# Transformer block: attention and convolution mixer, then routed mixture of experts

A Trainium2 kernel in raw Bass, and a series of changes to it. Each change is traced through the code, then its result is given.

After the mixer and the router, the kernel walks a list of expert passes that all engines step through with the same pass number q. PE multiplies gathered tokens by `w1_sb`, DVE and ACT form the gated activation, and PE multiplies by `w2_sb`. A row pass (128 slots) yields `ytok` through `down_rows` and `take_rows`, and a wider quad pass yields `yT`, `y_turned` and `y_quads` through `down`, `take_yT`, `turn_y` and `weigh_quads`. Pool gathers the next pass's tokens and adds results into `out` by indirect DMA, while sync loads the next weights and biases. Counting semaphores order everything: most rise by a fixed amount per pass (`added` rises by 16 or 128), and a branch that skips some work raises the matching counts with `sem_inc`.

## The inputs

The reference program's inputs, by name, type and shape:

~~~text
x: float32 [1, 1024, 1024]
norm1_g: float32 [1024]
w_in: float32 [1024, 1792]
conv_w: float32 [31, 512]
conv_b: float32 [512]
conv_ln_g: float32 [512]
conv_ln_b: float32 [512]
q_norm_g: float32 [64]
k_norm_g: float32 [64]
sinks: float32 [8]
w_out: float32 [1024, 1024]
norm2_g: float32 [1024]
router_w: float32 [1024, 32]
router_b: float32 [32]
w1: float32 [32, 1024, 2048]
b1: float32 [32, 2048]
w2: float32 [32, 1024, 1024]
b2: float32 [32, 1024]
~~~

## The kernel

This version passes the check below. Parts that the changes do not touch are left out, as marked.

~~~python
from contextlib import ExitStack
import numpy as np
import concourse.bass as bass
from concourse import mybir
P = 128
SEQ, D = 1024, 1024
NT = SEQ // P
KD = D // P
D_CONV, WIDTH = 512, 31
CT = D_CONV // P
PAD = WIDTH - 1
HD, NH, NKV = 64, 8, 2
GROUP = NH // NKV
QKV = NH * HD + 2 * NKV * HD
CHUNK = 64
WIN = 3 * CHUNK
NE, TOPK, FF = 32, 4, 1024
MT = FF // P
SLOTS = 256
WIDTHS = [128, 136, 144, 152, 176, 192, 256]
TQ = 64
QMAX = NE + SEQ * TOPK // SLOTS
QROW = D // 4 + NE
ROW = 4 * QROW
LIMIT, ALPHA, EPS = 7.0, 1.702, 1e-5
NEG = -1.0e30
HALF = 512
BANK_PAIRS = ((0, 2), (1, 3))
def hybrid_block(nc, x, norm1_g, w_in, conv_w, conv_b, conv_ln_g, conv_ln_b, q_norm_g, k_norm_g, sinks,
                 w_out, norm2_g, router_w, router_b, w1, b1, w2, b2, out):
    f32, bf16, i32, u32 = mybir.dt.float32, mybir.dt.bfloat16, mybir.dt.int32, mybir.dt.uint32
    ALU, ACT, AX = mybir.AluOpType, mybir.ActivationFunctionType, mybir.AxisListType
# ... lines 33 to 35 left out
    rows_d = nc.dram_tensor("token_rows", [SEQ, ROW], f32, kind="Internal").ap()
    quads_d = rows_d.rearrange("s (q c) -> (s q) c", q=4)
    out_quads = out2.rearrange("s (q c) -> (s q) c", q=4)
    with ExitStack() as ctx:
        ctx.enter_context(nc.allow_non_contiguous_dma(reason="small constants"))
        def sb(name, shape, dt=f32):
            return ctx.enter_context(nc.sbuf_tensor(name, shape, dt))
        def sem(name):
            return ctx.enter_context(nc.semaphore(name))
        KW = 256
# ... lines 46 to 77 left out
        S = part(9.5, NH, WIN)
# ... lines 79 to 180 left out
        def col(c):
            return cols[:, c:c + 1]
        bank = [ctx.enter_context(nc.psum_tensor(f"bank{b}", [P, HALF], f32)) for b in range(8)]
# ... lines 184 to 226 left out
        N_ROWS, N_SMALL = 10, 4
        ATTN = range(NT)
        EARLY, UNITS = 2, 2 * CT
        def unit_of(s):
            return EARLY + s if EARLY + s < UNITS else None
        block = ctx.enter_context(nc.Block())
        def store_rows(sp, t):
            sp.wait_ge(h_ready, t + 1)
            sp.dma_start(out2[t * P:(t + 1) * P, :], hb[:, t % 4, :]).then_inc(h_out[t % 4], 16)
            sp.wait_ge(gate_ready, t + 1)
            sp.dma_start(rows_d[t * P:(t + 1) * P, :], vrow[:, t % 2, :]).then_inc(row_out[t % 2], 16)
        def expert(w, e):
            return w[e] if isinstance(e, int) else w[ds(e, 1), :, :].rearrange("e a b -> (e a) b")
        def load_w1(sp, c, e):
            src = expert(w1, e)
            for side in range(2):
                lo = side * FF + c * HALF
                sp.dma_start(w1_sb[:, :, lo:lo + HALF],
                             src[:, lo:lo + HALF].rearrange("(k p) n -> p k n", p=P)).then_inc(w1_in[c], 16)
        def load_w2(sp, c, e):
            src = expert(w2, e)
            sp.dma_start(w2_sb[:, :, c * HALF:(c + 1) * HALF],
                         src[:, c * HALF:(c + 1) * HALF].rearrange("(k p) n -> p k n", p=P)).then_inc(w2_in[c], 16)
        def load_b2(sp, e):
            src = b2[e:e + 1, :] if isinstance(e, int) else b2[ds(e, 1), :]
            sp.dma_start(b2_rows, src.to_broadcast([P, D])).then_inc(b2_in, 16)
            sp.dma_start(b2c[:], src.rearrange("o (p d) -> (o p) d", d=KD)).then_inc(b2c_in, 16)
        @block.sync
        def _(sp):
            def rows(v, n):
                return v.rearrange("(r c) -> r c", r=n)
# ... lines 258 to 264 left out
            for dst, src in as_rows:
                sp.dma_start(dst, src).then_inc(rows_in, 16)
            for t in range(NT):
                sp.dma_start(xin[:, t, :], x2[t * P:(t + 1) * P, :]).then_inc(x_in[t], 16)
# ... lines 269 to 280 left out
            sp.wait_ge(conv_done, 2)
            sp.dma_start(g2_row, norm2_g.rearrange("(o n) -> o n", o=1).to_broadcast([P, D])).then_inc(g2_in, 16)
            for t in range(NT):
                if t >= 2:
# ... lines 285 to 303 left out
            load_b2(sp, 0)
            sp.wait_ge(tab_ready, 1)
            n_pass = sp.value_load(tabI[0:1, 3 * TQ:3 * TQ + 1], min_val=NE, max_val=QMAX)
            with sp.Fori(1, n_pass) as q:
                e = sp.value_load(tabI[0:1, ds(q, 1)], min_val=0, max_val=NE - 1)
                for c in range(2):
                    sp.wait_ge(hid_mm, q * MT + (4 * c + 4 - MT))
                    load_w1(sp, c, e)
                sp.wait_ge(y_mm, q * KD)
                for c in range(2):
                    load_w2(sp, c, e)
                sp.wait_ge(y_ready, q)
                load_b2(sp, e)
        def mixed_bank(t):
            return 6 if t == 0 else 2 * (t % 2)
        def older_bank(s):
            return 5 if s == NT - 1 else 2
        def o_bank(s):
            return 4 if s == NT - 1 else 3
        def gather_first(pool):
            pool.wait_ge(idx_ready, 1)
            pool.sem_inc(pool_past, 1)
            for h in range(2):
                pool.indirect_dma_start(out=gath[:, h, :], out_offset=None, in_=rows_d,
                                        in_offset=bass.IndirectOffsetOnAxis(ap=idx_next[:, h:h + 1], axis=0)
                                        ).then_inc(gath_in[h], 16)
        def gather_quads(pool, groups):
            pool.sem_inc(pool_past, 1)
            for g in groups:
                pool.indirect_dma_start(out=gath_q[:, g, :], out_offset=None, in_=quads_d,
                                        in_offset=bass.IndirectOffsetOnAxis(ap=idx_q[:, g:g + 1], axis=0)
                                        ).then_inc(quad_in, 16)
        def add_rows(pool):
            pool.sem_inc(pool_past, 1)
            pool.indirect_dma_start(out=out2, out_offset=bass.IndirectOffsetOnAxis(ap=idx_cur[:, 0:1], axis=0),
                                    in_=ytok, in_offset=None, compute_op=ALU.add).then_inc(added, 16)
        def add_quads(pool, groups):
            pool.sem_inc(pool_past, 1)
            for g in groups:
                pool.indirect_dma_start(out=out_quads,
                                        out_offset=bass.IndirectOffsetOnAxis(ap=idx_q_cur[:, g:g + 1], axis=0),
                                        in_=y_quads[:, g, :], in_offset=None, compute_op=ALU.add).then_inc(added, 16)
        @block.gpsimd
        def _(pool):
            own = [0]
            def link(ins):
                own[0] += 1
                ins.then_inc(pool_own, 1)
                pool.wait_ge(pool_own, own[0])
            def rsqrt_mean(dst, src, n, done):
                w = src.shape[-1]
                link(pool.tensor_scalar(src, src, 1.0 / n, EPS, ALU.mult, ALU.add))
                pool.tensor_tensor(dst, src, mhalf[:, 0:w], ALU.pow).then_inc(done, 1)
            link(pool.memset(ident[:], 0.0))
            link(pool.affine_select(out=ident[:], in_=ident[:], compare_op=ALU.not_equal, fill=1.0, base=0,
                                    pattern=[[-1, P]], channel_multiplier=1))
            pool.sem_inc(ident_ready, 1)
# ... lines 361 to 382 left out
            def glu(i):
                pool.wait_ge(glu_ev, 2 * (i + 1))
                c, h = divmod(i, 2)
                pool.tensor_tensor(zT[:, c, PAD + h * HALF:PAD + (h + 1) * HALF], sigb[:, i % 2, :],
                                   valb[:, i % 2, :], ALU.mult).then_inc(z_ready, 1)
            def qk_rsqrt(s):
                pool.wait_ge(hss, s + 1)
                if s >= 1:
                    pool.wait_ge(qn_ready, s)
                rsqrt_mean(rs[:, 1, 0:10], ss[:, 1, 0:10], HD, hrs)
# ... lines 393 to 421 left out
            with pool.Fori(0, n_pass) as q:
                pool.wait_ge(added, pool.snap(sent, min_val=32, max_val=32 + 128 * QMAX))
                pool.sem_inc(landed, 1)
                over = pool.value_load(tabI[0:1, ds(q + TQ, 1)])
                pool.wait_ge(idx_q_ready, q + 1)
                for i in range(4):
                    pool.wait_ge(hid_mm, q * 8 + 5 + i)
                    gather_quads(pool, (2 * i, 2 * i + 1))
                with pool.If(over < 1):
                    pool.wait_ge(y_ready, q + 1)
                    add_rows(pool)
                    pool.reg_add(sent, sent, 16)
                with pool.Else():
                    for i in range(4):
                        pool.wait_ge(quads_ready, q * 4 + (i + 2))
                        add_quads(pool, (2 * i, 2 * i + 1))
                    pool.reg_add(sent, sent, 128)
            pool.wait_ge(added, pool.snap(sent, min_val=32, max_val=32 + 128 * QMAX))
        def act_pass(a, q, over):
            q8 = a.snap(q * 8)
            q2 = a.snap(q * 2)
            def sigmoids():
                for m in range(MT):
                    a.wait_ge(g1_ready, q8 + m + 1)
                    a.wait_ge(sg_free, q8 + m + 1)
                    a.activation(sg[:, m % 2, :], g1[:, m % 2, :], ACT.Sigmoid, scale=ALPHA).then_inc(sg_ready, 1)
            def take_yT(d):
                if d == 0:
                    a.wait_ge(b2c_in, q * 16 + 16)
                    a.wait_ge(turned, q + 1)
                a.wait_ge(y_mm, q8 + d + 1)
                a.activation(yT[:, d, :], bank[2 + d % 2][:, 0:SLOTS], ACT.Identity, bias=b2c[:, d:d + 1]).then_inc(yT_ev, 1)
            def weigh_quads():
                a.wait_ge(cur_ready, q + 1)
                a.wait_ge(turned, q + 2)
                for g in range(8):
                    last = a.activation(y_quads[:, g, :].rearrange("p (i d) -> p d i", d=KD),
                                        y_turned[:, g, :].rearrange("p (d i) -> p d i", d=KD), ACT.Copy,
                                        scale=gate_q_cur[:, g:g + 1])
                    if g % 2 == 1:
                        last.then_inc(quads_ready, 1)
            def take_rows(b):
                a.wait_ge(yt_mm, q2 + b + 1)
                a.sem_inc(y_mm, KD // 2)
                if b == 0:
                    a.wait_ge(cur_ready, q + 1)
                a.activation(ytok[:, b * HALF:(b + 1) * HALF], bank[4 + b][:], ACT.Copy,
                             scale=gate_cur[:, 0:1]).then_inc(yt_ev, 1)
            with a.If(over < 1):
                sigmoids()
                a.sem_inc(yT_ev, KD)
                take_rows(0)
                take_rows(1)
                a.sem_inc(quads_ready, 4)
            with a.Else():
                sigmoids()
                a.sem_inc(yt_mm, 2)
                a.sem_inc(yt_ev, 2)
                for d in range(KD):
                    take_yT(d)
                weigh_quads()
        @block.scalar
        def _(a):
            own = [0]
            def link(ins):
                own[0] += 1
                ins.then_inc(act_own, 1)
                a.wait_ge(act_own, own[0])
            def rows(v, n):
                return v.rearrange("(r c) -> r c", r=n)
            small = [(rows_b1, b1.rearrange("e (m c) -> (e m) c", c=P).rearrange("(g r) c -> r g c", r=P)),
                     (rw[:], router_w.rearrange("(k p) e -> p k e", p=P)),
                     (sink[:], rows(sinks, 1).to_broadcast([P, NH])),
                     (rb[:], rows(router_b, 1).to_broadcast([P, NE]))]
            assert len(small) == N_SMALL
            def square_x(t):
                a.wait_ge(x_in[t], 16)
                if t >= 1:
                    a.wait_ge(xss, t)
                a.activation(sqx, xin[:, t, :], ACT.Square, accum_out=ss[:, 0, t:t + 1]).then_inc(xss, 1)
            def take_uT(g):
                h, k = divmod(g, KD)
                a.wait_ge(ut_mm, g + 1)
                a.activation(uT[:, k, h * HALF:(h + 1) * HALF], bank[6][:], ACT.Copy, scale=col(G1 + k)
                             ).then_inc(ut_act, 1)
            for t in range(6):
                square_x(t)
            for dst, src in small:
                a.dma_start(dst, src).then_inc(small_in, 16)
            a.wait_ge(cols_done, 1)
            take_uT(0)
# ... lines 513 to 515 left out
            for g in range(4, 2 * KD, 2):
                take_uT(g)
            def take_gate(i, src):
                if i >= 2:
                    a.wait_ge(z_ready, i - 1)
                a.activation(sigb[:, i % 2, :], src[:], ACT.Sigmoid).then_inc(glu_ev, 1)
            def take_val(i, src):
                a.activation(valb[:, i % 2, :], src[:], ACT.Copy).then_inc(glu_ev, 1)
            def tap_zero(i):
                c, h = divmod(i, 2)
                a.wait_ge(z_ready, i + 1)
                a.activation(cT[:, c, h * HALF:(h + 1) * HALF], zT[:, c, h * HALF:(h + 1) * HALF], ACT.Identity,
                             scale=col(CW + c * WIDTH), bias=col(CB + c)).then_inc(first_tap, 1)
# ... lines 529 to 533 left out
            def take_q(s):
                a.wait_ge(q_mm, s + 1)
                a.activation(qs[:, 0:HALF], bank[4][:], ACT.Copy)
                a.activation(sq[:, 0:HALF], bank[4][:], ACT.Square).then_inc(q_ev, 1)
            def take_kv(s):
                a.wait_ge(kv_mm, s + 1)
                if s >= 1:
                    a.wait_ge(qn_ready, s)
                a.activation(qs[:, HALF:HALF + P], bank[5][:, 0:P], ACT.Copy)
                a.activation(sq[:, HALF:HALF + P], bank[5][:, 0:P], ACT.Square)
                a.activation(vv[:, s, :], bank[5][:, P:2 * P], ACT.Copy).then_inc(kv_ev, 1)
            def take_qT(s):
                a.wait_ge(qt_mm, s + 1)
                a.activation(qT, bank[6][:].rearrange("p (j q) -> p j q", j=GROUP), ACT.Copy, scale=col(QG))
                a.activation(kT[:, CHUNK + s * P:CHUNK + (s + 1) * P], bank[7][:, 0:P], ACT.Copy, scale=col(KG)
                             ).then_inc(qt_ev, 1)
# ... lines 550 to 570 left out
            def normalize(s):
                a.wait_ge(e_ready, s + 1)
                a.wait_ge(rden_ready, s + 1)
                for h in range(NH):
                    p_ = prob[:, h, CHUNK:]
                    last = a.activation(p_, p_, ACT.Copy, scale=rden[:, h:h + 1])
                last.then_inc(p_ready, 1)
# ... lines 578 to 585 left out
            def take_o(s):
                a.wait_ge(o_mm, s + 1)
                a.activation(aT[:, :, s * P:(s + 1) * P], bank[o_bank(s)][:].rearrange("p (j q) -> p j q", j=GROUP), ACT.Copy
                             ).then_inc(o_ev, 1)
            def squares(h):
                if h == 1:
                    a.wait_ge(var_mm, 1)
                for c in range(CT):
                    a.wait_ge(cen_done, CT * h + c + 1)
                    a.activation(sqT[:, c, :], cT[:, c, h * HALF:(h + 1) * HALF], ACT.Square).then_inc(csq_done, 1)
            def swish(h):
                for c in range(CT):
                    a.wait_ge(cn_done, CT * h + c + 1)
                    src = cT[:, c, h * HALF:(h + 1) * HALF]
                    a.activation(src, src, ACT.Silu, bias=col(LB + c), scale=col(LG + c)).then_inc(mix_ready, 1)
            take_kv(0)
            take_q(0)
# ... lines 603 to 635 left out
            def h_square(t):
                a.wait_ge(h_ready, t + 1)
                if t >= 1:
                    a.wait_ge(h_sq, t)
                a.activation(hsq, hb[:, t % 4, :], ACT.Square, accum_out=ss[:, 2, t:t + 1]
                             ).then_inc(h_sq, 1)
            def take_vT(t, sides=(0, 1)):
                if t >= 1:
                    a.wait_ge(lt_mm, t)
                for b in sides:
                    a.wait_ge(vt_mm, 2 * t + b + 1)
                    a.activation(vT[:, 4 * b:4 * b + 4, :], bank[4 + b][:].rearrange("p (k q) -> p k q", k=4),
                                 ACT.Copy).then_inc(vt_ev, 1)
            def take_lT(t):
                a.wait_ge(lt_mm, t + 1)
                a.activation(lgT[:], bank[6][:, 0:P], ACT.Copy).then_inc(lt_ev, 1)
            def gate_exp(t):
                a.wait_ge(lg_neg, t + 1)
                a.activation(eg[:], lg[:], ACT.Exp, bias=gs[:, 0:1]).then_inc(eg_ready, 1)
# ... lines 655 to 694 left out
        OWN = 32
        def take_codes(v):
            return v.tensor_copy(idf[:], bank[6][:, 0:4])
        def take_idx(v, dst):
            codes = idf[:].rearrange("p (h c) -> p c h", c=2)
            return v.scalar_tensor_tensor(dst, codes[:, 0], float(P), codes[:, 1], ALU.mult, ALU.add)
        def dve_pass(v, q, e, e_next, prep, one_hots):
# ... lines 702 to 704 left out
            def link(ins):
                own[0] += 1
                ins.then_inc(dve_loop, 1)
                v.wait_ge(dve_loop, q32 + own[0])
            link(v.tensor_copy(b1c[:], b1T[:, ds(e * (2 * MT), 2 * MT)]))
            def hidden_a(m):
                r = m % 2
                if m >= 2:
                    v.wait_ge(act_ready, q8 + (m - 1))
                v.wait_ge(hid_mm, q8 + m + 1)
                v.tensor_scalar(g1[:, r, :], bank[r][:, 0:SLOTS], b1c[:, m:m + 1], LIMIT, ALU.add, ALU.min
                                ).then_inc(g1_ready, 1)
                v.tensor_scalar(l1[:, r, :], bank[r][:, SLOTS:], b1c[:, MT + m:MT + m + 1], LIMIT + 1.0,
                                ALU.add, ALU.min).then_inc(hid_free, 1)
            def hidden_b(m):
                r = m % 2
                v.wait_ge(sg_ready, q8 + m + 1)
                own[0] += 1
                v.tensor_tensor(tt[:, r, :], g1[:, r, :], sg[:, r, :], ALU.mult).then_inc(dve_loop, 1)
# ... lines 724 to 730 left out
            for m in range(1, MT):
                hidden_a(m)
                if m < MT - 1:
                    hidden_b(m - 1)
                if m == MT - 2:
                    hidden_b(m)
                if m == 2:
                    v.wait_ge(idx_mm, q + 2)
                    link(take_codes(v))
                    link(take_idx(v, idxf[:]))
                    link(v.tensor_copy(idx_pass[:], idx_next[:]))
                    v.tensor_copy(idx_next[:], idxf[:]).then_inc(idx_ready, 1)
                    v.tensor_tensor(spots[:], idxf[:].unsqueeze(2).to_broadcast([P, 2, 4]),
                                    quad[:].unsqueeze(1).to_broadcast([P, 2, 4]), ALU.mult).then_inc(spots_ready, 1)
                if m == 3:
                    v.wait_ge(spread_mm, q + 2)
                    link(v.tensor_copy(idx_q_pass[:], idx_q[:]))
                    v.tensor_scalar(idx_q[:], bank[6][:, 16:24], 4.0, quad_id[:], ALU.mult, ALU.add
                                    ).then_inc(idx_q_ready, 1)
                if m == 6:
                    v.wait_ge(landed, q + 1)
                    v.tensor_copy(idx_cur[:], idx_pass[:])
                    v.tensor_copy(idx_q_cur[:], idx_q_pass[:])
                    v.tensor_copy(gate_q_cur[:], gate_q_pass[:])
                    link(v.tensor_copy(gate_cur[:], gate_pass[:]))
                    v.sem_inc(cur_ready, 1)
            hidden_b(MT - 1)
            def turn_y(d):
                v.wait_ge(yT_ev, q8 + d + 3)
                return v.transpose(y_turned[:, :, d * 32:(d + 1) * 32], yT[:, d, :].rearrange("p (g r) -> p g r", r=32))
            v.wait_ge(quads_ready, q * 4 + 1)
            for d in range(KD // 2):
                turn_y(d)
            v.wait_ge(quad_in, q * 128 + 128)
            for g in range(8):
                ins = v.transpose(xT[:, :, g * 32:(g + 1) * 32], gath_q[:, g, 0:D // 4].rearrange("p (k r) -> p k r", k=KD))
                if g % 2 == 1:
                    ins.then_inc(xt_ev, 1)
            link(v.tensor_tensor(gsel[:], gath_q[:, :, ds(e_next + D // 4, 1)].rearrange("p (h g) o -> p h (g o)", h=2),
                                 quad[:].unsqueeze(1).to_broadcast([P, 2, 4]), ALU.mult))
            v.tensor_reduce(gate_pass[:], gsel[:], AX.X, ALU.add)
            link(v.tensor_copy(gate_q_pass[:], gath_q[:, :, ds(e_next + D // 4, 1)].rearrange("p g o -> p (g o)")))
            v.sem_inc(dve_loop, OWN - own[0])
            for d in range(KD // 2, KD):
                last = turn_y(d)
            last.then_inc(turned, 1)
            q16 = v.snap(q * 16 + 16)
            v.wait_ge(b2c_in, q16)
            v.wait_ge(b2_in, q16)
            for b in range(2):
                v.wait_ge(yt_ev, q * 2 + b + 1)
                y = ytok[:, b * HALF:(b + 1) * HALF]
                last = v.scalar_tensor_tensor(y, b2_rows[:, b * HALF:(b + 1) * HALF], gate_cur[:, 0:1], y,
                                              ALU.mult, ALU.add)
            last.then_inc(y_ready, 1)
        @block.vector
        def _(v):
            own = [0]
            def link(ins):
                own[0] += 1
                ins.then_inc(dve_own, 1)
                v.wait_ge(dve_own, own[0])
# ... lines 793 to 795 left out
            def norm_x(t):
                v.wait_ge(xrs, t + 1)
                v.tensor_scalar(xin[:, t, :], xin[:, t, :], rs[:, 0, t:t + 1], None, ALU.mult).then_inc(u_ready, 1)
            def take_uT(g):
                h, k = divmod(g, KD)
                v.wait_ge(ut_mm, g + 1)
                v.tensor_scalar(uT[:, k, h * HALF:(h + 1) * HALF], bank[7][:], col(G1 + k), None, ALU.mult
                                ).then_inc(ut_dve, 1)
# ... lines 804 to 811 left out
            v.wait_ge(ident_ready, 1)
            link(v.tensor_reduce(fold[:], ident[:].rearrange("p (g e) -> p e g", g=4), AX.X, ALU.add))
            v.tensor_copy(copies[:].rearrange("p (q e) -> p q e", q=4), fold[:].unsqueeze(1).to_broadcast([P, 4, NE])
                          ).then_inc(fold_ready, 1)
            link(v.tensor_reduce(quad[:], ident[:].rearrange("p (g e) -> p g e", g=4), AX.X, ALU.add))
            link(v.scalar_tensor_tensor(quad_id[:], quad[:, 2:3], 2.0, quad[:, 1:2], ALU.mult, ALU.add))
            link(v.scalar_tensor_tensor(quad_id[:], quad[:, 3:4], 3.0, quad_id[:], ALU.mult, ALU.add))
            v.wait_ge(consts, 1)
            v.wait_ge(fold_ready, 1)
# ... lines 821 to 828 left out
            b1v = b1T[:].rearrange("p (e s) -> p e s", e=NE)
            v.tensor_scalar_add(b1v[:, :, MT:], b1v[:, :, MT:], 1.0).then_inc(b1_done, 1)
            SPLIT = 16
            taps = [(0, 0, 1, j) for j in range(1, 1 + SPLIT)]
# ... lines 833 to 845 left out
            def some_taps(n, blocks):
                halves = 0
                while taps and halves < 2 * n and 2 * taps[0][0] + taps[0][2] <= blocks:
                    halves += taps[0][2] - taps[0][1]
                    tap(*taps.pop(0))
            def norm_qk(s, blocks):
# ... lines 852 to 862 left out
                v.tensor_tensor(qn[:, GROUP], qs[:, HALF:HALF + P].rearrange("p (g d) -> p g d", g=NKV),
                                r[:, NH:10].unsqueeze(2).to_broadcast([P, NKV, HD]), ALU.mult).then_inc(qn_ready, 1)
            def softmax_a(s):
                v.wait_ge(s_ev, 4 * s + 4)
                link(v.tensor_reduce(mx[:], S, AX.X, ALU.max))
                link(v.tensor_tensor(mx[:], mx[:], sink[:], ALU.max))
                v.tensor_scalar_mul(nmx[:], mx[:], -1.0)
                v.tensor_tensor(sd[:], sink[:], mx[:], ALU.subtract).then_inc(m_ready, 1)
            def softmax_b(s):
                v.wait_ge(e_ready, s + 1)
                link(v.tensor_tensor(den[:], den[:], es[:], ALU.add))
                v.reciprocal(rden[:], den[:]).then_inc(rden_ready, 1)
            def center(h):
                v.wait_ge(mean_mm, h + 1)
                for c in range(CT):
                    t_ = cT[:, c, h * HALF:(h + 1) * HALF]
                    v.tensor_tensor(t_, t_, bank[5][:], ALU.subtract).then_inc(cen_done, 1)
            def deviation(h):
                v.wait_ge(var_mm, h + 1)
                v.tensor_scalar_add(lnv[:, h, :], bank[4][:, 0:NT // 2], EPS).then_inc(lvar, 1)
            def rescale(h):
                v.wait_ge(ln_mm, h + 1)
                v.wait_ge(cen_done, CT * (h + 1))
                for c in range(CT):
                    t_ = cT[:, c, h * HALF:(h + 1) * HALF]
                    v.tensor_tensor(t_, t_, bank[4][:], ALU.mult).then_inc(cn_done, 1)
# ... lines 889 to 936 left out
            def route(t):
# ... lines 938 to 954 left out
                v.tensor_scalar(vrow[:, t % 2, :].rearrange("p (q c) -> p q c", q=4)[:, :, D // 4:],
                                gg[:].unsqueeze(1).to_broadcast([P, 4, NE]), gs[:, 2:3], None, ALU.mult).then_inc(gate_ready, 1)
            for t in range(NT - 1):
                residual(t)
# ... lines 959 to 980 left out
            def prep(ranks, base):
                return v.tensor_scalar(r8[:], ranks, base, None, ALU.subtract)
            def one_hots():
                for t in range(NT):
                    last = v.tensor_scalar(onehot[:, t, :], iota_s[:], r8[:, t:t + 1], None, ALU.is_equal)
                last.then_inc(oh_ready, 1)
# ... lines 987 to 989 left out
            link(take_codes(v))
            take_idx(v, idx_next[:]).then_inc(idx_ready, 1)
            ROUNDS = P // NE
            left, tier, circ, keys, hits = (cand[:, i, :] for i in range(5))
            EXPERT, BASE, OWN_KEY, OWN_CIRC, AT, RUN, WRAP, TIER, PACK = range(9)
            def t1(c):
                return tc[:, c:c + 1]
            link(v.tensor_tensor(left.rearrange("p (j e) -> p j e", j=ROUNDS), nE[:].unsqueeze(1).to_broadcast([P, ROUNDS, NE]),
                                 given[:].rearrange("p (j e) -> p j e", j=ROUNDS), ALU.subtract))
            link(v.tensor_scalar(tier, left, float(WIDTHS[0]), None, ALU.is_gt))
# ... lines 1000 to 1008 left out
            link(v.scalar_tensor_tensor(keys, circ, float(P), iota_c[:], ALU.mult, ALU.add))
            link(v.tensor_tensor(hits, keys, ident[:], ALU.mult))
            link(v.tensor_reduce(t1(OWN_KEY), hits, AX.X, ALU.add))
            v.tensor_scalar(t1(OWN_CIRC), t1(OWN_KEY), qcol[:], 1.0 / P, ALU.subtract, ALU.mult)
# ... lines 1013 to 1020 left out
            link(v.tensor_scalar(place[:], iota_c[:, 0:TQ], t1(AT), None, ALU.is_equal))
            for i, c in enumerate((EXPERT, TIER, PACK, BASE)):
                last = v.tensor_scalar(diag[:, i * TQ:(i + 1) * TQ], place[:], t1(c), None, ALU.mult)
            last.then_inc(diag_ready, 1)
            v.wait_ge(tab_mm, 1)
            v.tensor_copy(tabI[:, 0:3 * TQ], bank[1][:, 0:3 * TQ])
            v.tensor_copy(baseB[:], bank[1][:, 3 * TQ:4 * TQ])
            v.tensor_scalar(tabI[:, 3 * TQ + 1:3 * TQ + 2], wraps[:], 0.0, 1.0, ALU.is_gt, ALU.add)
            v.tensor_scalar(tabI[:, 3 * TQ:3 * TQ + 1], dead[:], -1.0, float(P), ALU.mult, ALU.add).then_inc(tab_ready, 1)
            for h in range(2):
                v.wait_ge(gath_in[h], 16)
            link(v.tensor_copy(gate_pass[:], gath[:, :, D // 4:D // 4 + 1].rearrange("p h o -> p (h o)")))
            link(take_idx(v, idxf[:]))
            v.tensor_tensor(spots[:], idxf[:].unsqueeze(2).to_broadcast([P, 2, 4]),
                            quad[:].unsqueeze(1).to_broadcast([P, 2, 4]), ALU.mult)
            v.tensor_tensor(gsel[:], gate_pass[:].unsqueeze(2).to_broadcast([P, 2, 4]),
                            quad[:].unsqueeze(1).to_broadcast([P, 2, 4]), ALU.mult).then_inc(spots_ready, 1)
            v.sem_inc(turned, 1)
            v.sem_inc(hid_free, 2)
            v.sem_inc(sg_free, 2)
            link(v.tensor_tensor(rka[:], tokid[:].unsqueeze(2).to_broadcast([P, NT, NE]), pos[:], ALU.subtract))
            link(v.tensor_tensor(rka[:], rka[:], nE[:].unsqueeze(1).to_broadcast([P, NT, NE]), ALU.add))
            link(v.tensor_tensor(rkd[:], pos[:], rka[:], ALU.subtract))
            link(v.tensor_tensor(rkd[:], rkd[:], Mf[:], ALU.mult))
            link(v.tensor_tensor(rank[:], rka[:], rkd[:], ALU.add))
            v.wait_ge(spread_mm, 1)
            v.tensor_copy(gate_q_pass[:], bank[3][:, 8:16])
            link(v.tensor_scalar(idx_q[:], bank[3][:, 0:8], 4.0, quad_id[:], ALU.mult, ALU.add))
            for i in range(4):
                v.wait_ge(h_out[i], 16 * (NT // 4))
            v.wait_ge(tab_ready, 1)
            n_pass = v.value_load(tabI[0:1, 3 * TQ:3 * TQ + 1], min_val=NE, max_val=QMAX)
            with v.Fori(0, n_pass) as q:
                e = v.value_load(tabI[0:1, ds(q, 1)])
                e_next = v.value_load(tabI[0:1, ds(q + 1, 1)])
                dve_pass(v, q, e, e_next, prep, one_hots)
        def pe_pass(pe, q, n, slots_to_tokens):
            mm = pe.matmul
            q2, q4, q8 = pe.snap(q * 2), pe.snap(q * 4 + 4), pe.snap(q * 8)
            q16, q32 = pe.snap(q * 16 + 16), pe.snap(q * 32 + 32)
            for m in range(MT):
                if m % 4 == 0:
                    pe.wait_ge(w1_in[m // 4], q32)
                pe.wait_ge(hid_free, q8 + m + 1)
                for side in range(2):
                    lo = side * FF + m * P
                    for k in range(KD):
                        if m == 0 and side == 0 and k == 0:
                            pe.wait_ge(xt_ev, q4)
                        last = mm(bank[m % 2][:, side * SLOTS:side * SLOTS + n],
                                  w1_sb[:, k, lo:lo + P], xT[:, k, 0:n],
                                  start=k == 0, stop=k == KD - 1)
                last.then_inc(hid_mm, 1)
                if m == 1:
                    slots_to_tokens(q + 2)
                if m == 3:
                    pe.wait_ge(spots_ready, q + 2)
                    mm(bank[6][:, 16:24], copies[:], spots[:].rearrange("p h g -> p (h g)"), start=True,
                       stop=True).then_inc(spread_mm, 1)
            def down(d, ms):
                if 0 in ms:
                    if d == 0:
                        for c in range(2):
                            pe.wait_ge(w2_in[c], q16)
                    pe.wait_ge(yT_ev, q8 + d + 1)
                for m in ms:
                    if d == 0 or (d == 1 and m == MT - 1):
                        pe.wait_ge(act_ready, q8 + m + 1)
                    last = mm(bank[2 + d % 2][:, 0:n],
                              w2_sb[:, m, :].rearrange("p (c d) -> p d c", d=KD)[:, d, :], act[:, m, 0:n],
                              start=m == 0, stop=m == MT - 1)
                if MT - 1 in ms:
                    last.then_inc(y_mm, 1)
            def down_rows(b, ms):
                if 0 in ms:
                    pe.wait_ge(w2_in[b], q16)
                    pe.wait_ge(yt_ev, q2)
                for m in ms:
                    if b == 0:
                        pe.wait_ge(act_ready, q8 + m + 1)
                    last = mm(bank[4 + b][:], act[:, m, 0:P], w2_sb[:, m, b * HALF:(b + 1) * HALF],
                              start=m == 0, stop=m == MT - 1)
                if MT - 1 in ms:
                    last.then_inc(yt_mm, 1)
            if n == P:
                down_rows(0, range(MT))
                down_rows(1, range(MT))
                return
            down(0, range(MT - 1))
            down(1, range(MT - 1))
            down(0, [MT - 1])
            down(1, [MT - 1])
            for d in range(2, KD):
                down(d, range(MT))
        @block.tensor
        def _(pe):
            mm = pe.matmul
            pe.wait_ge(ident_ready, 1)
            pe.wait_ge(rows_in, 16 * N_ROWS)
            pe.transpose(bank[4][:, 0:30], rows30[0:30, :], ident[0:30, 0:30])
            for c in range(CT):
                last = pe.transpose(bank[4][:, CW + c * WIDTH:CW + (c + 1) * WIDTH], rows_cw[0:WIDTH, c * P:(c + 1) * P],
                                    ident[0:WIDTH, 0:WIDTH])
            last.then_inc(cols_mm, 1)
            def trans_u(h):
                pe.wait_ge(u_ready, 4 * (h + 1))
                for g in range(h * KD, (h + 1) * KD):
                    if g >= 2:
                        pe.wait_ge(ut_act if g % 2 == 0 else ut_dve, g // 2)
                    for t in range(4):
                        last = pe.transpose(bank[6 + g % 2][:, t * P:(t + 1) * P],
                                            xin[:, 4 * h + t, (g % KD) * P:(g % KD + 1) * P], ident[:])
                    last.then_inc(ut_mm, 1)
            def gated(i, side, dst):
                c, h = divmod(i, 2)
                lo = side * D_CONV + c * P
                for k in range(KD):
                    last = mm(dst[:], w_cv[:, k, lo:lo + P], uT[:, k, h * HALF:(h + 1) * HALF],
                              start=k == 0, stop=k == KD - 1)
                return last
            for i in range(EARLY):
# ... lines 1142 to 1144 left out
                else:
                    pe.wait_ge(small_in, 16 * N_SMALL)
                    for g in range(4):
                        last = pe.transpose(bank[5][:, g * P:(g + 1) * P], rows_b1[:, g, :], ident[:])
                    last.then_inc(b1_mm, 1)
                pe.wait_ge(ut_act, KD // 2 * (i + 1))
# ... lines 1151 to 1154 left out
            def gate_unit(s):
                pe.wait_ge(glu_ev, 2 * unit_of(s))
                if s >= 1:
                    pe.wait_ge(s_ev, 4 * (s - 1) + 2)
                gated(unit_of(s), 1, bank[2]).then_inc(gate_mm, 1)
            def val_unit(s):
                pe.wait_ge(qt_ev, s + 1)
                gated(unit_of(s), 0, bank[7]).then_inc(val_mm, 1)
# ... lines 1163 to 1182 left out
            def trans_q(s):
# ... lines 1184 to 1189 left out
                if s >= 1 and unit_of(s - 1) is not None:
                    pe.wait_ge(glu_ev, 2 * unit_of(s - 1) + 2)
                pe.transpose(bank[7][:, 0:P], flat[:, GROUP, :], ident[:]).then_inc(qt_mm, 1)
            def scores(s):
                pe.wait_ge(qt_ev, s + 1)
# ... lines 1195 to 1279 left out
            def spread(h):
                pe.wait_ge(lrs, h + 1)
                for t in range(NT // 2):
                    last = pe.transpose(bank[4][:, t * P:(t + 1) * P], lnr[:, h, t:t + 1].to_broadcast([P, P]), ident[:])
                last.then_inc(ln_mm, 1)
# ... lines 1285 to 1317 left out
            def keep_busy(n):
                for _ in range(n):
                    mm(bank[3][:, 0:SLOTS], ident[:], b1T[:, 0:SLOTS], start=True, stop=True)
            def fold_logits(u):
                pe.wait_ge(lt_ev, u + 1)
                mm(bank[6][:, P:P + NE], lgT[:], fold[:], start=True, stop=True).then_inc(lg_mm, 1)
            def turn_rows(u, sides=(0, 1)):
                if u == 0:
# ... lines 1326 to 1383 left out
            def rank_terms(t, us):
                for u in us:
                    pe.wait_ge(mask_ready, u + 1)
                    last = mm(bank[0][:, t * NE:(t + 1) * NE], tri_b[:] if u == t else ones_b[:], Mb[:, u, :],
                              start=u == 0, stop=u == min(t, NT - 1))
                return last
# ... lines 1390 to 1396 left out
            def slots_to_tokens(n):
                pe.wait_ge(oh_ready, n)
                for h in range(2):
                    for t in range(NT):
                        last = mm(bank[6][:, 2 * h:2 * h + 2], onehot[:, t, h * P:(h + 1) * P], tokcode[:, t, :],
                                  start=t == 0, stop=t == NT - 1)
                last.then_inc(idx_mm, 1)
            slots_to_tokens(1)
            keep_busy(11)
            def first_x(i, h):
                if i >= 2 and h == 0:
                    pe.wait_ge(xt_ev, i - 1)
                for k in (2 * i, 2 * i + 1):
                    at = (k % 2) * SLOTS + h * P
                    last = pe.transpose(bank[6 + i % 2][:, at:at + P], first_tok[:, h, k * P:(k + 1) * P], ident[:])
                if h == 1:
                    last.then_inc(xt_mm, 1)
            for h in range(2):
                pe.wait_ge(first_tok_ready, h + 1)
                for i in range(2):
                    first_x(i, h)
                if h == 0:
                    keep_busy(3)
                    pe.wait_ge(diag_ready, 1)
                    mm(bank[1][:, 0:4 * TQ], ones_f[:], diag[:], start=True, stop=True).then_inc(tab_mm, 1)
            for h in range(2):
                first_x(2, h)
            pe.wait_ge(tab_ready, 1)
            pe.wait_ge(spots_ready, 1)
            for i, src in enumerate((spots, gsel)):
                last = mm(bank[3][:, 8 * i:8 * i + 8], copies[:], src[:].rearrange("p h g -> p (h g)"), start=True, stop=True)
            last.then_inc(spread_mm, 1)
            n_laps = pe.value_load(tabI[0:1, 3 * TQ + 1:3 * TQ + 2], min_val=1, max_val=2)
            for h in range(2):
                first_x(3, h)
            done = pe.alloc_register("passes_done")
            pe.reg_mov(done, 0)
            with pe.Fori(0, n_laps) as lap:
                lap_base = pe.snap(lap * (len(WIDTHS) * P))
                def passes(length, n):
                    with pe.Fori(0, length):
                        q = pe.snap(done, min_val=0, max_val=QMAX - 1)
                        pe_pass(pe, q, n, slots_to_tokens)
                        pe.reg_add(done, done, 1)
                for i, n in enumerate(WIDTHS):
                    first = pe.snap(done, min_val=0, max_val=QMAX)
                    entry = pe.value_load(tabI[0:1, ds(first + 2 * TQ, 1)])
                    entry = pe.snap(entry - lap_base)
                    with pe.If(entry < (i + 1) * P):
                        length = pe.snap(entry - i * P, min_val=1, max_val=QMAX)
                        passes(length, n)
_INS = ["x", "norm1_g", "w_in", "conv_w", "conv_b", "conv_ln_g", "conv_ln_b", "q_norm_g", "k_norm_g", "sinks",
        "w_out", "norm2_g", "router_w", "router_b", "w1", "b1", "w2", "b2"]
def kernel(**inputs):
    import concourse.bacc as bacc
    from concourse.bass_utils import run_bass_kernel_spmd
    nc = bacc.Bacc("TRN2", target_bir_lowering=False, num_devices=1)
    arrays, args = {}, []
    for name in _INS:
        a = np.ascontiguousarray(inputs[name])
        arrays[f"in_{name}"] = a
        args.append(nc.dram_tensor(f"in_{name}", a.shape, mybir.dt.from_np(a.dtype), kind="ExternalInput").ap())
    out = nc.dram_tensor("out", (1, SEQ, D), mybir.dt.float32, kind="ExternalOutput").ap()
    hybrid_block(nc, *args, out)
    r = run_bass_kernel_spmd(nc, [arrays], core_ids=[0])
    return r.results[0]["out"]
~~~

## The check

Each version is built for the chip and then run in the instruction-level simulator with its race detector on. The run must end, and the outputs must be finite and agree with the reference within bounds. A version can fail by a data race (a PSUM bank conflict among them), a semaphore race, a deadlock, NaN or inf, wrong values, a read of memory that it has not written, or a refusal by the build. The simulator fills memory that was never written with NaN and refuses most reads of bytes that still belong to an earlier tile.

## Change 1, to the kernel above

~~~diff
--- before.py
+++ after.py
@@ -434,6 +434,8 @@
                 with pool.Else():
                     for i in range(4):
                         pool.wait_ge(quads_ready, q * 4 + (i + 2))
+                        if i >= 1:
+                            pool.wait_ge(hid_mm, q * 8 + (8 + i))
                         add_quads(pool, (2 * i, 2 * i + 1))
                     pool.reg_add(sent, sent, 128)
             pool.wait_ge(added, pool.snap(sent, min_val=32, max_val=32 + 128 * QMAX))
@@ -1445,6 +1447,7 @@
                     with pe.If(entry < (i + 1) * P):
                         length = pe.snap(entry - i * P, min_val=1, max_val=QMAX)
                         passes(length, n)
+            pe.sem_inc(hid_mm, 4)
 _INS = ["x", "norm1_g", "w_in", "conv_w", "conv_b", "conv_ln_g", "conv_ln_b", "q_norm_g", "k_norm_g", "sinks",
         "w_out", "norm2_g", "router_w", "router_b", "w1", "b1", "w2", "b2"]
 def kernel(**inputs):
~~~

The change makes pool wait, before each `add_quads` call after the first, for one more hidden matmul of the following pass, and raises `hid_mm` by 4 after PE's last pass. Two things are to be checked: whether PE and `dve_pass` reach those `hid_mm` counts without anything pool does later, and whether the closing `pe.sem_inc` completes the last pass's counts without releasing another `hid_mm` waiter early.

In quad pass q the three new waits ask `hid_mm` for 8q+9, 8q+10 and 8q+11: matmuls m = 0, 1 and 2 of pass q+1. Their `xT` comes from DVE's transposes behind `v.wait_ge(quad_in, q * 128 + 128)`, and pool issued those eight gathers, 16 each, before its first add. `hid_free` starts two ahead, so m = 2 needs one `hidden_a` of pass q+1, and `slots_to_tokens` in front of it needs that pass's `one_hots`. DVE needs pool's adds finished only at the `landed` wait under `if m == 6`, which stands after `hidden_a(6)`. Sync's `load_w1` for pass q+1 waits for `hid_mm`, behind `y_mm` and `y_ready` waits that pass q-1 fills. The counts arrive with the adds outstanding.

`hid_mm` gains 8 per pass, so N passes end at 8N. Pool's last waits ask for 8N+1 to 8N+3, and the closing 4 gives 8N+4. The other waiters, `hidden_a`, the gathers and `load_w1`, ask for at most 8N. Before the closing increment PE has waited in `down_rows` or `down` for `act_ready` up to `q8 + 8`; that last block derives from the `g1` of `hidden_a(7)`, which itself waited for 8N. Only pool's waits are released.

Verdict: it passes the check.

Result: the version passed the check.

## Change 2, on top of change 1

~~~diff
--- before.py
+++ after.py
@@ -1081,18 +1081,28 @@
                        stop=True).then_inc(spread_mm, 1)
             def down(d, ms):
                 if 0 in ms:
-                    if d == 0:
-                        for c in range(2):
-                            pe.wait_ge(w2_in[c], q16)
+                    if d % 4 == 0:
+                        pe.wait_ge(w2_in[d // 4], q16)
                     pe.wait_ge(yT_ev, q8 + d + 1)
                 for m in ms:
                     if d == 0 or (d == 1 and m == MT - 1):
                         pe.wait_ge(act_ready, q8 + m + 1)
                     last = mm(bank[2 + d % 2][:, 0:n],
-                              w2_sb[:, m, :].rearrange("p (c d) -> p d c", d=KD)[:, d, :], act[:, m, 0:n],
+                              w2_sb[:, m, d * P:(d + 1) * P], act[:, m, 0:n],
                               start=m == 0, stop=m == MT - 1)
                 if MT - 1 in ms:
                     last.then_inc(y_mm, 1)
+            def trans_y(d):
+                pe.wait_ge(yT_ev, q8 + d + 3)
+                if d == 0:
+                    pe.wait_ge(yt_ev, q2)
+                if d == 4:
+                    pe.wait_ge(yt_ev, q2 + 1)
+                c = (d % 4) * P
+                pe.transpose(bank[4 + d // 4][:, c:c + P], yT[:, d, 0:P], ident[:])
+                last = pe.transpose(bank[7][:, c:c + P], yT[:, d, P:], ident[:])
+                if d % 4 == 3:
+                    last.then_inc(yt_mm, 1)
             def down_rows(b, ms):
                 if 0 in ms:
                     pe.wait_ge(w2_in[b], q16)
~~~

The change has `down` take contiguous blocks of `w2_sb` columns instead of every eighth column, waits for each half of `w2_sb` separately, and defines `trans_y` without calling it. Two things are to be checked: whether the output columns in `yT[:, d, :]` match the order that `b2c` and `weigh_quads` assume, and whether each `w2_in` wait covers all columns that `down` reads.

`down(d, …)` now feeds PE columns 128d to 128d+127 of `w2_sb`, so partition c of `yT[:, d, :]` holds output column 128d + c. `b2c` is loaded through `"o (p d) -> (o p) d"` and holds `b2` entry 8c + d at row c, column d. `turn_y` transposes 32×32 blocks, so partition c = 32a + i lands in quadrant a at 32d + i, and `weigh_quads` stores it through `"p (i d) -> p d i"` at 8i + d. `idx_q` sends quadrant a to quarter a of the row, so the value is added at column 256a + 8i + d = 8c + d.

The two orders agree where 127d = 7c, that is for 2 of 1024 columns. With c = 0 and d = 1, the product for column 128 gets the bias of column 1 and is added to column 1.

`load_w2` puts columns 512c to 512c+511 under `w2_in[c]`. Blocks 0 to 3 lie in half 0 and blocks 4 to 7 in half 1, so the waits at d = 0 and d = 4 cover every read. The loads are sound, but every quad pass adds its expert output to permuted columns.

Verdict: it gives wrong values.

Result: the version gave wrong values.

~~~text
output 0 (1, 1024, 1024): relative error 3.744e-01 (under 2e-2 is asked for); farthest at (0, 565, 540): -4.034946918487549 for -0.4302670955657959
~~~

## Change 3, on top of change 1

~~~diff
--- before.py
+++ after.py
@@ -313,6 +313,7 @@
                 for c in range(2):
                     load_w2(sp, c, e)
                 sp.wait_ge(y_ready, q)
+                sp.wait_ge(b2c_in, q * 16)
                 load_b2(sp, e)
         def mixed_bank(t):
             return 6 if t == 0 else 2 * (t % 2)
@@ -470,8 +471,8 @@
                 a.activation(ytok[:, b * HALF:(b + 1) * HALF], bank[4 + b][:], ACT.Copy,
                              scale=gate_cur[:, 0:1]).then_inc(yt_ev, 1)
             with a.If(over < 1):
+                a.sem_inc(yT_ev, KD)
                 sigmoids()
-                a.sem_inc(yT_ev, KD)
                 take_rows(0)
                 take_rows(1)
                 a.sem_inc(quads_ready, 4)
@@ -776,9 +777,7 @@
             for d in range(KD // 2, KD):
                 last = turn_y(d)
             last.then_inc(turned, 1)
-            q16 = v.snap(q * 16 + 16)
-            v.wait_ge(b2c_in, q16)
-            v.wait_ge(b2_in, q16)
+            v.wait_ge(b2_in, q * 16 + 16)
             for b in range(2):
                 v.wait_ge(yt_ev, q * 2 + b + 1)
                 y = ytok[:, b * HALF:(b + 1) * HALF]
~~~

The change moves the `b2c_in` wait from `dve_pass` to sync, ahead of the next `load_b2`, and raises `yT_ev` before `sigmoids` in row passes. Two things are to be checked: whether each `b2c` load stays ordered against the previous load and the `take_yT` reads, and whether the `yT_ev` counts that `down` and `turn_y` await still imply finished `take_yT` calls.

On trip q sync has issued q `b2c` loads of 16 each, so `sp.wait_ge(b2c_in, q * 16)` asks for all of them in full. The next load starts after they have landed, and no count mixes two loads. `take_yT(0)` of pass q awaits `q * 16 + 16`, its own load. The overwrite of `b2c` also stands behind `sp.wait_ge(y_ready, q)`. DVE raises that at the end of pass q-1, after `turn_y(7)`. `yT_ev` runs two ahead: `down(d)` asks for `q8 + d + 1` to reuse the bank of d-2, and `turn_y(d)` asks for two more, which is `take_yT(d)` completed. So all eight reads of `b2c` are over. Row passes use `b2_rows`, and its `b2_in` wait stays in `dve_pass`.

A row pass raises `yT_ev` by 8 at its start. After quad pass q, ACT has already met `a.wait_ge(turned, q + 2)` in `weigh_quads`, and DVE raises that after `turn_y(7)`. `take_yT(7)` had waited for the `y_mm` of `down(7)`. No `yT_ev` wait of the quad pass is pending. `take_yT(0)` of a later quad pass awaits `turned, q + 1`, past the row pass's `turn_y` reads.

Verdict: it passes the check.

Result: the version passed the check.
